# A change to a kernel

A Trainium2 kernel in raw Bass. Each change is traced through the code before it is run; then its result is given, and at the end why.

## The inputs

From the reference program:

~~~python
D_MODEL = 2048
BATCH = 1
SEQ = 512
DEPTH = 1
DEC_BATCH = 8
DEC_SEQ = 8
PAST_LEN = 1024
PAGE_SIZE = 128
HEAD_DIM = 128
POOL_WINDOWS = (2, 4, 8, 16)
POOL_GROUPS = len(POOL_WINDOWS)
POOL_GROUP_WIDTH = D_MODEL // 16
POOL_WIDTH = POOL_GROUPS * POOL_GROUP_WIDTH
POOL_STATE = max(POOL_WINDOWS) - 1
FOX_HEADS = D_MODEL // 256
FOX_WIDTH = FOX_HEADS * HEAD_DIM
MEM_HEADS = 4
MEM_WIDTH = MEM_HEADS * HEAD_DIM
N_MEM = 256
N_BRANCH = 3
IN_COLS = POOL_WIDTH + 3 * FOX_WIDTH + FOX_HEADS + MEM_WIDTH + N_BRANCH * D_MODEL
Q_BLOCK = 128
FORGET_BIAS = 3.0
PEER_HEADS = 8
PEER_N_KEYS = 128
PEER_N_EXPERTS = PEER_N_KEYS * PEER_N_KEYS
PEER_KEY_DIM = 256
PEER_HALF = PEER_KEY_DIM // 2
PEER_TOPK = 16
PEER_BLOCK = 128
RMS_EPS = 1e-6
kernel_name = "pool_fox_mem_peer_hybrid_step"
F32 = jnp.float32
~~~

The reference program's inputs, by name, type and shape:

~~~text
x_prompt: float32 [1, 512, 2048]
x_sample: float32 [8, 8, 2048]
cache_k: float32 [1, 80, 128, 8, 128]
cache_v: float32 [1, 80, 128, 8, 128]
cache_logf: float32 [1, 80, 128, 8]
state_pool: float32 [1, 8, 15, 512]
cache_mem_k: float32 [1, 8, 256, 4, 128]
cache_mem_v: float32 [1, 8, 256, 4, 128]
page_table: int32 [8, 8]
mem_prompt: float32 [1, 256, 2048]
norm_mix_g: float32 [1, 2048]
w_in: float32 [1, 2048, 10248]
b_f: float32 [1, 8]
pool_w: float32 [1, 4, 128, 128]
pool_scale: float32 [1, 512]
mem_norm_g: float32 [1, 2048]
w_mem_k: float32 [1, 2048, 512]
w_mem_v: float32 [1, 2048, 512]
w_up_pool: float32 [1, 512, 2048]
w_up_fox: float32 [1, 1024, 2048]
w_up_mem: float32 [1, 512, 2048]
w_out: float32 [1, 2048, 2048]
norm_ffn_g: float32 [1, 2048]
w_peer_q: float32 [1, 2048, 2048]
peer_subkeys: float32 [1, 8, 2, 128, 128]
peer_u: float32 [1, 16384, 2048]
peer_v: float32 [1, 16384, 2048]
norm_final_g: float32 [2048]
~~~

## The kernel

This version passes the check below. Parts that the changes do not touch are left out, as marked.

~~~python
import numpy as np
from contextlib import ExitStack
import concourse.bass as bass
from concourse import mybir
F32, F32R, I32, U32 = mybir.dt.float32, mybir.dt.float32r, mybir.dt.int32, mybir.dt.uint32
ACT, ALU, AX = mybir.ActivationFunctionType, mybir.AluOpType, mybir.AxisListType
D = 2048
P = 128
KC = D // P
T_P, T_S = 512, 64
T = T_P + T_S
DB, DT = 8, 8
FOX, MEM, HD = 8, 4, 128
N_MEM = 256
PAGES, PAGE = 8, 128
# ... lines 16 to 21 left out
PH, PK, PTOP, NKEY = 8, 16, 16, 128
NEXP = PH * PTOP
N_EXPERTS = NKEY * NKEY
NTILE = N_EXPERTS // P
GRP = 8
TB, TPB = T - P, T_P - P
ND = TB - P
NB = 4
COLS, ROWS = [ND, 0, P, 2 * P], [P, P, P, ND - 2 * P]
# ... lines 31 to 34 left out
RING_K, RING_V = 6, 5
WARM_OUT = 22
BASE = 16512
O_IDENT, O_SMALL, O_MKT, O_MVTOK, O_GB, O_ATT, O_Z, O_R1 = 0, 512, 1536, 5632, 9728, 17920, 27168, 103200
O_X1 = O_ATT
O_CAUS, O_LF, O_CP, O_CS, O_CNT = O_ATT, O_ATT + 512, O_ATT + 2816, O_ATT + 4864, O_ATT + 8992
O_R2, O_W = O_R1 + KC * T * 4, O_R1 + 2 * KC * T * 4
O_R1T, O_R2T, O_ZT = O_R1 + KC * TB * 4, O_R2 + KC * TB * 4, O_Z + NZ * TB * 4
def build(nc, a):
    ctx = ExitStack()
    def at(name, shape, dtype, offset):
        return nc.alloc_sbuf_tensor_at(name, shape, dtype, offset=BASE + offset)
    live = []
    def sem(name):
        live.append(nc.alloc_semaphore(name=name))
        return live[-1]
    def recycle(keep=()):
        nc.clear_and_free_semaphores([x for x in live if x not in keep])
        live[:] = list(keep)
        nc.all_engine_barrier()
# ... lines 55 to 60 stand in the diff
        ident = at("ident", [P, P], F32, O_IDENT)
        small = at("small", [P, 64], F32, O_SMALL)
        b_f, pool_scale = small[0:FOX, 0:1], small[:, 4:8]
        ss, ms, rstd = small[:, 8:13], small[:, 16:21], small[:, 24:29]
        ss_m, ms_m, rstd_m = small[:, 32:34], small[:, 36:38], small[:, 40:42]
# ... lines 66 to 74 left out
        acc = ctx.enter_context(nc.psum_tensor("acc", [P, 2, 2, 512], F32))
        tps = ctx.enter_context(nc.psum_tensor("tps", [P, 4, 512], F32))
        def stream_sems(tag):
            return dict(loaded=[sem(f"{tag}_w_loaded{k}") for k in range(4)], hi=sem(f"{tag}_hi_ready"), lo=sem(f"{tag}_lo_ready"),
                        mm=sem(f"{tag}_half_done"), act=sem(f"{tag}_act_drained"))
        def load_half(sp, q, j, rows):
            if j >= 4:
                sp.wait_ge(q["mm"], j - 3)
            sp.dma_start(raw[:, j % 4, :], rows).then_inc(q["loaded"][j % 4], 16)
        def hi_half(act, q, j):
            act.wait_ge(q["loaded"][j % 4], 16 * (j // 4 + 1))
# ... lines 86 to 89 left out
        def multiply_half(pe, q, par, h, x_hi, x_lo, cn, out, before=None):
            for c in range(8):
                cc = 8 * h + c
                if before:
                    before(cc)
                dst, first, last_c = out(cc)
                wh, wl = (w[:, 2 * par + h, c * P:(c + 1) * P] for w in (w_hi, w_lo))
                for p_, (l_, r_) in enumerate(((wh, x_hi), (wh, x_lo), (wl, x_hi))):
                    last = nc.tensor.matmul(dst, l_, r_[:, cc, 0:cn], start=(cc == first and p_ == 0), stop=(cc == last_c and p_ == 2))
# ... lines 99 to 101 left out
        def mem_norm_programs(load, x_of, x_hi, x_lo, stat, xn, ahead):
            ss_, ms_, r_ = stat
# ... lines 104 to 106 left out
            def turned(b, g):
                return (acc[:, g // 2, g % 2, :] if b else tps[:, g, :]).rearrange("p (c t) -> p c t", c=4)
            def on_sp(sp):
                sp.dma_start(x_of(0), load(0)).then_inc(s_x[0], 16)
                sp.dma_start(g_row[:], a["mem_norm_g"].rearrange("(o d) -> o d", o=1).to_broadcast([P, D])).then_inc(s_g, 16)
                for dst, name in ((ident[:], "ident"), (pool_scale, "pool_scale"), (b_f, "b_f")):
                    sp.dma_start(dst, a[name]).then_inc(s_g, 16)
# ... lines 114 to 128 left out
            def on_dve(dve):
                def norm(b):
# ... lines 131 to 133 left out
                    nc.vector.reciprocal(r_[:, b:b + 1], ms_[:, b:b + 1]).then_inc(s_r, 1)
                    dve.wait_ge(s_r, b + 1)
                    nc.vector.scalar_tensor_tensor(out=xn[:, b, :], in0=x_of(b), scalar=r_[:, b:b + 1], in1=g_row[:],
# ... lines 137 to 202 left out
        with nc.Block() as block:
# ... lines 204 to 219 left out
            def _(act):
# ... lines 221 to 230 left out
                def hi_out(b):
                    n, c0 = X_ROWS[b], X_AT[b] - P
                    for g in range(2 if b else 4):
                        act.wait_ge(s_tp, 4 * b + g + 1)
                        dst = x_t[:, 4 * g:4 * g + 4, c0:c0 + n] if b else xf_hi[:, 4 * g:4 * g + 4, :]
                        nc.scalar.activation(dst, tps[:, g, 0:4 * n].rearrange("p (c t) -> p c t", c=4), ACT.Copy).then_inc(s_xh, 1)
                def drain_mem(n):
                    act.wait_ge(q["mm"], 2 * n + 2)
                    nc.scalar.activation(mkv_t[:, n, :], acc[:, n % 2, 0, 0:N_MEM], ACT.Copy).then_inc(q["act"], 1)
# ... lines 240 to 297 left out
            def _(pe):
# ... lines 299 to 313 left out
                for n in range(NM):
                    for h in range(2):
# ... lines 316 to 318 left out
                        multiply_half(pe, q, n % 2, h, mn_hi, mn_lo, N_MEM, lambda cc: (acc[:, n % 2, 0, 0:N_MEM], 0, KC - 1),
                                      before=(lambda cc: pe.wait_ge(s_mlo, 5 + cc // 4)) if n == 0 else None)
# ... lines 321 to 344 left out
        place = [O_Z + 49664]
        def then(name, shape, dtype):
            size = int(np.prod(shape[1:])) * 4
            t_ = at(name, shape, dtype, place[0])
            place[0] += (size + 31) // 32 * 32
            return t_
# ... lines 351 to 362 left out
        place = [O_Z]
# ... lines 364 to 367 left out
        place = [O_Z + 8 * TB * 4]
# ... lines 369 to 371 left out
        TOP_AT = place[0]
# ... lines 373 to 385 left out
        s_nc, s_nr, s_h0, s_h0t, s_h0c = (sem(f"first_norm_{x}") for x in ("chain", "root", "rows", "transposed", "copied"))
# ... lines 387 to 425 left out
        with nc.Block() as block:
            @block.sync
            def _(sp):
# ... lines 429 to 432 left out
                for k in (2, 3, 0, 1):
                    sp.wait_ge(s_used, max(j for j in range(2 * NA) if j % 8 == k) + 1)
                    sp.dma_start(raw[:, k, :], half_rows("w_z", 2 * U0 + k)).then_inc(q1["loaded"][k], 16)
# ... lines 436 to 459 left out
            def _(act):
# ... lines 461 to 476 left out
                def place_z(g):
# ... lines 478 to 480 left out
                    for s, (name, n) in enumerate(stripes_of(g)):
                        if name == "w_z":
                            dst = k_first[:, n - K0, :] if K0 <= n < V0 else z_first[:, n, :]
# ... lines 484 to 562 left out
            def _(dve):
# ... lines 564 to 571 left out
                def windows(g, w):
                    src, sh, lo = fa, 1, 1
                    while sh < w:
                        dst = fb if src is not fb else fc
# ... lines 576 to 596 left out
                def summed():
# ... lines 598 to 603 left out
                def negmax(p):
                    nk = P if UNITS0[p][0] == "fox" else N_MEM
                    dve.wait_ge(S0["logits"], p + 1)
                    nc.vector.reduce_max(stat_f[:, p % 2:p % 2 + 1], tps[:, p % 2, 0:nk], AX.X).then_inc(S0["max"], 1)
# ... lines 608 to 616 left out
                def drain_head(p):
                    kind, h = UNITS0[p]
                    dve.wait_ge(S0["weighted"], p + 1)
                    nc.vector.tensor_copy(b_first[:, (4 if kind == "fox" else 12) + h, :], tps[:, 3, 0:P]).then_inc(S0["drained"], 1)
# ... lines 621 to 666 left out
                for n in range(KC):
                    dve.wait_ge(s_used, 2 * (OUT_A + n) + 2)
                    dst = x1_first[:, n * P:(n + 1) * P]
                    nc.vector.tensor_tensor(dst, ring4(n, 1), dst, ALU.add).then_inc(s_oadd, 1)
                dve.wait_ge(s_osq, KC)
                nc.vector.reduce_sum(fs[:, 16:17], fs[:, 0:KC], AX.X).then_inc(s_nc, 1)
# ... lines 673 to 689 left out
            def _(pe):
                def one(i, x, out, before=None, rows=False):
                    for h in range(2):
                        j = 2 * i + h
                        pe.wait_ge(s_al[j % 8], 16 * (j // 8 + 1))
                        for c in range(8):
# ... lines 696 to 698 left out
                            dst, first, last_c = out(cc)
                            l_, r_ = w_a[:, j % 8, c * P:(c + 1) * P], x[:, cc, :]
                            if rows:
                                l_, r_ = r_, l_
# ... lines 703 to 738 left out
                def logits(p):
                    kind, h = UNITS0[p]
# ... lines 741 to 755 left out
                def weigh(p):
                    kind, h = UNITS0[p]
# ... lines 758 to 781 left out
                def turn_m(n):
# ... lines 783 to 785 left out
                    nc.tensor.transpose(tps[:, 2 + n % 2, 0:P], m_tok[:, n % 2, :], ident[:]).then_inc(s_mtp, 1)
# ... lines 787 to 841 left out
        O_TMP = O_Z + 15 * TB * 4
        place = [O_TMP]
# ... lines 844 to 857 left out
        place = [TOP_AT]
# ... lines 859 to 867 left out
        place = [O_R2T]
# ... lines 869 to 913 left out
        with nc.Block() as block:
# ... lines 915 to 920 left out
            def _(pool):
# ... lines 922 to 931 left out
                cells = route_dram.rearrange("(q p j c) o -> q p j (c o)", q=8, p=P, c=512)
# ... lines 933 to 1030 left out
            def _(dve):
                link = linker(dve, s_un)
                pick = linker(dve, s_tk)
# ... lines 1034 to 1044 left out
                def windows(g, w):
                    src, sh, lo = source[g]
                    while sh < w:
                        dst = ub if src is not ub else uc
# ... lines 1049 to 1081 left out
                def summed():
# ... lines 1083 to 1169 left out
            def _(pe):
# ... lines 1171 to 1174 left out
                def one(i, s):
                    for h in range(2):
# ... lines 1177 to 1179 left out
                        multiply_half(pe, q1, s % 2, h, x_hi, x_lo, TB, lambda cc: (acc[:, s % 2, 0, 0:TB], 0, KC - 1),
                                      before=x_ready if isinstance(i, int) and 2 * i + s == 0 else None)
# ... lines 1182 to 1198 left out
        O_K = O_R2 + 4 * FOX * HD * 4
# ... lines 1200 to 1251 left out
        place = [O_K + RING_K * 4096]
# ... lines 1253 to 1265 left out
        PAIRS, QUADS = DB // 2, DB // 4
# ... lines 1267 to 1270 left out
        def keys(c, n):
            kind, _, i = units[c][n]
# ... lines 1273 to 1308 left out
        S = {c: {x: sem(f"att_{w}_{x}") for x in ("logits", "max", "negmax", "exps", "recips", "probs", "weighted", "drained")}
             for c, w in (("p", "prompt"), ("s", "sample"))}
# ... lines 1311 to 1328 left out
        with nc.Block() as block:
# ... lines 1330 to 1337 left out
            def _(pool):
                def place_q(u):
                    nb, nh, q0, dst = (2, FOX, Q0, qz) if u < PAIRS else (4, MEM, QM0, qzm)
# ... lines 1341 to 1362 left out
            def _(dve):
# ... lines 1364 to 1394 left out
                def drain(n):
                    kind, h, i = units["p"][n]
# ... lines 1397 to 1418 left out
            def _(act):
# ... lines 1420 to 1432 left out
                def copy_turned(c, n, g):
# ... lines 1434 to 1439 left out
                    dst = pt_p[:, n % 2] if c == "p" else pt_s[:]
                    nch = min(4, chunks(c, n) - 4 * g)
                    rows = min(P, keys(c, n) - 4 * g * P)
                    nc.scalar.activation(dst[0:rows, 4 * g:4 * g + nch, 0:P], tbank[0:rows, 0:nch * P].rearrange("p (c t) -> p c t", c=nch),
                                         ACT.Copy).then_inc(s_tc, 1)
                def place_result(u):
                    kind, g, _ = units["s"][u]
# ... lines 1447 to 1473 left out
            def _(pe):
                def make_logits(n):
                    kind, h, i = units["p"][n]
# ... lines 1477 to 1508 left out
                def keys_pair(u, k):
# ... lines 1510 to 1513 left out
                    if k < 0:
                        for b in range(2):
                            for g in range(2):
                                r0, half = b * 64 + 32 * g, slice(32 * g, 32 * g + 32)
                                dst = s_logits[2][r0:r0 + 32, 0:T_S]
# ... lines 1519 to 1554 left out
                def weigh(n):
                    kind, h, i = units["p"][n]
# ... lines 1557 to 1566 left out
                def values_item(item):
# ... lines 1568 to 1587 left out
                    for hh in range(FOX):
                        r0, q0, c0 = b * 64 + hh * DT, 32 * (hh % 4), (2 * b + hh // 4) * HD
                        if k >= 0:
                            l_, r_ = pt_s[:, k, r0:r0 + 32], v_ring[:, j % RING_V, hh * HD:(hh + 1) * HD]
                        else:
                            l_, r_ = pt_s[0:64, PAGES, r0:r0 + 32], v_tok[0:64, 3, hh * HD:(hh + 1) * HD]
# ... lines 1594 to 1646 left out
        O_T = O_X1 + NB * D * 4
        x1 = at("x1", [P, NB, D], F32, O_X1)
# ... lines 1649 to 1664 left out
        with nc.Block() as block:
            @block.sync
            def _(sp):
                for j in range(2 * KC):
                    load_half(sp, q3, j, half_rows("w_up", j))
                for j in range(4):
                    sp.wait_ge(q3["mm"], 2 * KC - 3 + j)
                    sp.dma_start(raw[:, j, :], half_rows("w_out", j)).then_inc(q4["loaded"][j], 16)
# ... lines 1673 to 1675 left out
            def _(pool):
# ... lines 1677 to 1686 left out
                for b in range(NB):
                    pool.dma_start(x1[0:ROWS[b], b, :], a["x"][P + COLS[b]:P + COLS[b] + ROWS[b], :]).then_inc(s_xl, 16)
# ... lines 1689 to 1694 left out
            def _(act):
# ... lines 1696 to 1701 left out
                def squares(n):
                    if n == 4:
                        act.wait_ge(s_gt, 1)
                        nc.scalar.activation(g_col[:], acc[:, 0, 1, 0:KC], ACT.Copy).then_inc(s_gc, 1)
# ... lines 1706 to 1727 left out
                for n in range(KC):
# ... lines 1729 to 1731 left out
                    nc.scalar.activation(mo[:, n % 2, :], acc[:, n % 2, 0, 0:TB], ACT.Copy).then_inc(q4["act"], 1)
# ... lines 1733 to 1739 left out
            def _(dve):
# ... lines 1741 to 1760 left out
                def added(n):
# ... lines 1762 to 1764 left out
                    dst = x1[:, 0:3, n * P:(n + 1) * P]
                    nc.vector.tensor_tensor(dst, tps[:, n % 4, 0:3 * P].rearrange("p (b t) -> p b t", b=3), dst, ALU.add)
                    dst = x1[0:ROWS[3], 3, n * P:(n + 1) * P]
                    nc.vector.tensor_tensor(dst, tps[0:ROWS[3], n % 4, 3 * P:4 * P], dst, ALU.add).then_inc(s_oa, 1)
# ... lines 1769 to 1798 left out
            def _(pe):
                for n in range(KC):
                    par = n % 2
                    def before(cc):
# ... lines 1803 to 1817 left out
                for n in range(KC):
                    for h in range(2):
# ... lines 1820 to 1826 left out
                        if n == 6 and h == 1:
                            pe.wait_ge(s_gf, 32)
                            nc.tensor.transpose(acc[:, 0, 1, 0:KC], g_rows[:], ident[0:KC, 0:KC]).then_inc(s_gt, 1)
                        multiply_half(pe, q4, n % 2, h, m_hi, m_lo, TB, lambda cc: (acc[:, n % 2, 0, 0:TB], 0, KC - 1),
                                      before=(lambda cc: pe.wait_ge(s_ml, cc + 1)) if n == 0 else None)
# ... lines 1832 to 1845 left out
        def split_hi(act, i, s, q):
            for h in range(2):
                j = 2 * s + h
                act.wait_ge(q["loaded"][j % 4], 16 * (i + j // 4 + 1))
                act.wait_ge(q["mm"], 4 * i + j + 1)
                nc.scalar.activation(slot(j)[0], raw[:, j % 4, :], ACT.Copy).then_inc(q["hi"], 1)
        def split_lo(dve, i, s, q):
            for h in range(2):
                j = 2 * s + h
                dve.wait_ge(q["hi"], 4 * i + j + 1)
                hi, lo = slot(j)
                nc.vector.tensor_tensor(lo, raw[:, j % 4, :], hi.bitcast(F32), ALU.subtract).then_inc(q["lo"], 1)
        def multiply_table(par, h, cn, q, before=None):
# ... lines 1859 to 1866 left out
        def first_halves(sp, name, q, behind=None, halves=0):
            for n in range(4):
# ... lines 1869 to 1871 left out
                sp.dma_start(raw[:, j, :], half_rows(name, j)).then_inc(q["loaded"][j], 16)
# ... lines 1873 to 1877 left out
        eidx = at("eidx", [P, NB, NEXP], I32, O_MKT)
        route = at("route", [P, NB, NEXP], I32, O_MKT + NB * NEXP * 4)
        gate = at("gate", [P, NB, NEXP], F32, O_MKT + 2 * NB * NEXP * 4)
# ... lines 1881 to 1886 left out
        place = [O_X1]
# ... lines 1888 to 1897 left out
        place = [O_X1 + 3 * D * 4]
# ... lines 1899 to 1903 left out
        wide, used = (then(x, [P, NB, PTOP], F32) for x in ("mask_wide", "mask_used"))
# ... lines 1905 to 1909 left out
        place = [O_T + 8192]
# ... lines 1911 to 1921 left out
        q7 = stream_sems("peerv")
# ... lines 1923 to 1933 left out
        O_EARLY = O_ZT - 4 * ND * 4
        assert place[0] <= O_EARLY
        early_t = at("early_tiles", [P, 2, 2, ND], F32, O_EARLY)
# ... lines 1937 to 1992 left out
        def table_u_sync(sp):
            def subkeys(h):
                sp.dma_start(sk[:, h % 2], a["subkeys"][:, 2 * h:2 * h + 2, :]).then_inc(s_skl[h % 2], 16)
            def half(j, k):
                kind, n = stripe(j // 2)
                row = (2 * n + j % 2) * P
                sp.dma_start(raw[:, k, :], a["w_pq" if kind == "q" else "w_peer_u"][row:row + P, :]).then_inc(q6["loaded"][k], 16)
# ... lines 2000 to 2012 left out
            with sp.Fori(U_IN * PH // 2, NTILE // 2) as i:
                for k in range(4):
                    sp.wait_ge(q6["lo"], 4 * i + k + 2 * NQ - 3)
                    sp.dma_start(raw[:, k, :], w[bass.ds((4 * i + k) * P, P), :]).then_inc(q6["loaded"][k], 16)
# ... lines 2017 to 2019 left out
            for t_ in range(2):
                sp.wait_ge(s_st[t_], 16)
                sp.dma_start(early_t[:, t_, 0, :], acts_dram[t_]).then_inc(s_early, 16)
                sp.dma_start(early_t[:, t_, 1, :], early_cells[t_]).then_inc(s_early, 16)
        def table_u_gpsimd(pool):
            def scatter(x):
# ... lines 2026 to 2030 left out
                pool.indirect_dma_start(route_dram, bass.IndirectOffsetOnAxis(ap=route[0:ROWS[b], b, n:n + 1], axis=0),
                                        gsum[0:ROWS[b], h % SUMS, b - 1, n % PTOP:n % PTOP + 1], None).then_inc(s_sct, 16)
            def gather(q):
                kind, n = order[q]
# ... lines 2035 to 2044 left out
                pool.indirect_dma_start(ring[q % NROW][:], None, a[table], bass.IndirectOffsetOnAxis(ap=at_, axis=0)).then_inc(s_gat[q % NROW], 16)
            for b in range(NB):
                pool.dma_start(x1_dram[COLS[b]:COLS[b] + ROWS[b], :], x1[0:ROWS[b], b, :]).then_inc(s_park, 16)
            x = q = 0
            for half in range(2 * NS_):
                asked = sum(at_ <= half for at_ in ask_at)
                if half and (q < asked or x < scatters_by(half)):
                    pool.wait_ge(q6["mm"], 4 + half)
# ... lines 2053 to 2060 left out
        def table_u_scalar(act):
            def drain_q(s, n):
# ... lines 2063 to 2066 left out
                nc.scalar.activation(qp[:, n % 2, :], acc[:, s % 2, 0, 0:TB], ACT.Copy).then_inc(q6["act"], 1)
            def drain_u(s, tile):
# ... lines 2069 to 2072 left out
                nc.scalar.activation(a_out[:, par, :], acc[:, s % 2, 0, 0:ND], ACT.Gelu).then_inc(q6["act"], 1)
                act.wait_ge(q6["act"], s + 3)
                act.dma_start(acts_dram[tile], a_out[:, par, :]).then_inc(s_st[par], 16)
            def copy_scores(h):
# ... lines 2077 to 2081 left out
                for g in range(2):
                    act.wait_ge(s_sco, 2 * h + g + 1)
                    nc.scalar.activation(sc[:, 2 * g:2 * g + 2].rearrange("p b l k -> p (b l k)"), acc[:, g, 1, :], ACT.Copy).then_inc(s_cop, 1)
# ... lines 2085 to 2096 left out
            for s in range(NS_ + 1):
# ... lines 2098 to 2101 left out
                if s == NS_:
                    for k in range(2):
                        act.wait_ge(q7["loaded"][k], 16)
                        act.wait_ge(q6["mm"], 2 * (NS_ - 2) + 6)
                        nc.scalar.activation(slot(k)[0], raw[:, k, :], ACT.Copy).then_inc(s_vhi, 1)
                if s:
                    kind, n = stripe(s - 1)
# ... lines 2109 to 2116 left out
            for s in range(2):
                act.wait_ge(s_st[s], 16 * NTILE // 2)
        def table_u_vector(dve):
# ... lines 2120 to 2151 left out
            def number(h):
                link(nc.vector.scalar_tensor_tensor(out=eid_f[:], in0=part[:, 0], scalar=float(NKEY), in1=part[:, 1], op0=ALU.mult, op1=ALU.add))
                nc.vector.tensor_copy(eidx[:, :, 16 * h:16 * h + 16], eid_f[:]).then_inc(s_num, 1)
# ... lines 2155 to 2169 left out
            def add_same(h, part_no):
# ... lines 2171 to 2182 left out
                if part_no == 2:
                    dve.sem_inc(s_head, 1)
            def add_last(k):
# ... lines 2186 to 2191 left out
                if k == h - 1:
                    dve.sem_inc(s_head, 1)
# ... lines 2194 to 2214 left out
            def row(q):
                kind, n = order[q]
# ... lines 2217 to 2236 left out
            for b in range(NB):
                nc.vector.tensor_scalar(diag[:, b, :], ident[:], rstd2[:, b:b + 1], None, ALU.mult).then_inc(s_nd, 1)
# ... lines 2239 to 2241 left out
            for s in range(NS_):
                if s:
                    split_lo(dve, s // 2, s % 2, q6)
                if s == 1:
                    dve.wait_ge(s_nlo, KC)
                    nc.vector.scalar_tensor_tensor(out=hrow, in0=x1[:, 0, :], scalar=rstd2[:, 0:1], in1=g_row[:],
# ... lines 2248 to 2267 left out
            nc.vector.tensor_tensor(wts[:], dots[:], gate[:, 0, :], ALU.mult).then_inc(s_ulast, 1)
        def table_u_tensor(pe):
            def one(s):
                for h in range(2):
# ... lines 2272 to 2274 left out
                    multiply_table(s % 2, h, TB if stripe(s)[0] == "q" else ND, q6)
            def scores(h):
# ... lines 2277 to 2280 left out
                for b in range(NB):
                    for p in range(2):
                        c0 = b % 2 * 256 + p * NKEY
                        last = nc.tensor.matmul(acc[:, b // 2, 1, c0:c0 + NKEY], qp[:, p, COLS[b]:COLS[b] + P], sk[:, h % 2, p, :],
# ... lines 2285 to 2287 left out
            def turn_chunk(c):
                if c >= 4:
                    pe.wait_ge(s_nlo, c - 3)
                for b in range(NB):
                    if c == 0:
                        pe.wait_ge(s_nd, b + 1)
                    last = nc.tensor.matmul(tps[:, c % 4, COLS[b]:COLS[b] + ROWS[b]], x1[0:ROWS[b], b, c * P:(c + 1) * P],
                                            diag[0:ROWS[b], b, 0:ROWS[b]], start=True, stop=True)
# ... lines 2296 to 2301 left out
            pe.sem_inc(q6["mm"], 4)
            pe.sem_inc(q6["act"], 2)
            turn_chunk(0)
            turn_chunk(1)
            for h in range(2):
                multiply_table(0, h, TB, q6, before=lambda cc: first_stripe(h, cc))
            for g in range(PH):
# ... lines 2309 to 2313 left out
                with pe.Fori(GROUP // 2 * g + 2, GROUP // 2 * (g + 1)) as i:
                    for s in range(2):
                        for h in range(2):
# ... lines 2317 to 2319 left out
                            multiply_table(s, h, ND, q6)
            with pe.Fori(GROUP // 2 * PH, NS_ // 2) as i:
                for s in range(2):
                    for h in range(2):
# ... lines 2324 to 2326 left out
                        multiply_table(s, h, ND, q6)
        q7["dve"] = sem("peerv_out_added")
        s_ulast = sem("weights_done")
        def behind_table_u(eng, stored=False):
            eng.wait_ge(q6["mm"], 2 * NS_ + 4)
            eng.wait_ge(s_ulast, 1)
            if stored:
# ... lines 2334 to 2349 stand in the diff
        s_hd, s_he = sem("first_odd_product"), sem("first_even_product")
        s_first, s_clr = [sem(f"first_tiles_loaded{k}") for k in range(GRP // 2)], sem("out_cleared")
        s_vgat = [sem(f"v_row_gathered{k}") for k in range(2)]
        s_vused, s_stg, s_ptick = sem("v_row_used"), sem("v_index_staged"), sem("v_tick")
        s_q0, s_m0, s_t0, s_r0, s_y0 = (sem(f"first_final_{x}") for x in ("squared", "mean", "root", "rstd", "normed"))
        s_yf = sem("first_y_stored")
# ... lines 2356 to 2368 stand in the diff
            def halves(i, k):
                sp.wait_ge(q7["lo"], 4 * i + k - 3)
                sp.dma_start(raw[:, k, :], w[bass.ds((4 * i + k) * P, P), :]).then_inc(q7["loaded"][k], 16)
            sp.dma_start(x1[:, 0, :], x1_dram[COLS[0]:COLS[0] + P, :]).then_inc(s_xback, 16)
            sp.dma_start(g_row[:], a["norm_final_g"].rearrange("(o d) -> o d", o=1).to_broadcast([P, D])).then_inc(s_g3, 16)
# ... lines 2374 to 2379 stand in the diff
                    if k % 2:
                        tile_of(i, k // 2)
            with sp.Fori((NTILE - GRP) // 2, NTILE // 2) as i:
                for k in range(4):
                    halves(i, k)
            sp.wait_ge(s_y0, 1)
            sp.dma_start(a["y"][0:P, :], x1_first[:]).then_inc(s_yf, 16)
        def table_v_gpsimd(pool):
            behind_table_u(pool, stored=True)
            pool.sem_inc(s_vused, 2)
            pool.sem_inc(s_hl, 2)
            def product(tile, par, loads):
                pool.wait_ge(s_ag[par], 32 * loads)
                pool.wait_ge(s_hl, tile + 1)
                nc.gpsimd.tensor_tensor(hf[:, par, :], ag[:, par, 0, :], ag[:, par, 1, :], ALU.mult).then_inc(s_hm, 1)
            def gather(n, s):
                nc.gpsimd.tensor_copy(stage_e[:, s, 0:1], eidx[:, 0, bass.ds(n, 1)] if not isinstance(n, int) else eidx[:, 0, n:n + 1]).then_inc(s_stg, 1)
                pool.wait_ge(s_stg, n + 1)
                pool.sem_inc(s_ptick, 1)
                pool.indirect_dma_start(ring_v[:, s, :], None, a["peer_v"],
                                        bass.IndirectOffsetOnAxis(ap=stage_e[:, s, 0:1], axis=0)).then_inc(s_vgat[s], 16)
            for t_ in range(2, GRP, 2):
                pool.wait_ge(s_first[t_ // 2], 32)
                nc.gpsimd.tensor_tensor(out_t[:, t_, :], out_t[:, t_, :], out_t[:, GRP + t_, :], ALU.mult).then_inc(s_he, 1)
            for s in range(2):
                gather(s, s)
            pool.wait_ge(s_hd, GRP // 2 + 1)
            pool.wait_ge(s_he, GRP // 2 - 1)
            pool.sem_inc(s_hm, GRP)
            for k in (2, 3, 0, 1):
# ... lines 2410 to 2415 stand in the diff
                    if build:
                        product(2 * i + s + GRP, s, i + 1)
                    pool.wait_ge(s_vused, n + 1)
# ... lines 2419 to 2429 stand in the diff
                    if s == 0 and between:
                        split(i, 1)
                        between()
                        before(i, s, par, j, build, first)
                    else:
                        before(i, s, par, j, build, first)
                        if s == 0 or ahead:
                            split(i, s + 1)
                    after(i, s, par, j, build)
            if start:
                body(0, 0, 0, between=start)
                with eng.Fori(1, GRP // 2) as j:
                    body(0, 0, j)
# ... lines 2443 to 2448 stand in the diff
            last = GRP * (NG // 2 - 1)
            beside(0)
            with eng.Fori(0, GRP // 2) as j:
                body(last, 0, j)
            beside(1)
            with eng.Fori(0, GRP // 2 - 1) as j:
                body(last + GRP // 2, 1, j, build=False)
            beside(2)
            body(last + GRP // 2, 1, GRP // 2 - 1, build=False, ahead=False)
        def slot_of(s, par, j):
            return bass.ds(GRP * (1 - par) + 2 * j + s, 1)
        def round_tile(act, tile, par, dst):
            act.wait_ge(s_hm, tile + 1)
            nc.scalar.activation(dst, hf[:, par:par + 1, :], ACT.Copy).then_inc(s_hh, 1)
        def table_v_scalar(act):
            behind_table_u(act)
            act.sem_inc(q7["hi"], 2)
            for t_ in range(GRP):
                act.wait_ge(*((s_hd, t_ // 2 + 2) if t_ % 2 else (s_he, t_ // 2) if t_ else (s_hd, 1)))
                nc.scalar.activation(t_hi[:, t_:t_ + 1, :], out_t[:, t_:t_ + 1, :], ACT.Copy).then_inc(s_hh, 1)
            def before(i, s, par, j, build, first):
                if build:
                    act.wait_ge(q7["mm"], 4 * first + 4)
                    round_tile(act, 2 * i + s + GRP, s, t_hi[:, slot_of(s, par, j), :])
            def beside(n):
                if n == 0:
                    nc.scalar.activation(tps[:].rearrange("p a c -> p (a c)"), x1_first[:], ACT.Square, accum_out=ss2[:, 4:5]).then_inc(s_q0, 1)
# ... lines 2476 to 2482 stand in the diff
                nc.vector.tensor_tensor(dst, hf[:, par:par + 1, :], hi.bitcast(F32), ALU.subtract).then_inc(s_hl, 1)
            behind_table_u(dve, stored=True)
            dve.sem_inc(q7["lo"], 2)
            def first_rest(t_):
                dve.wait_ge(s_hh, t_ + 1)
# ... lines 2488 to 2494 stand in the diff
                dve.wait_ge(s_first[t_ // 2], 32)
                nc.vector.tensor_tensor(out_t[:, t_, :], out_t[:, t_, :], out_t[:, GRP + t_, :], ALU.mult).then_inc(s_hd, 1)
# ... lines 2497 to 2502 stand in the diff
                if build:
                    sl = slot_of(s, par, j)
                    rest(2 * i + s + GRP, s, t_lo[:, sl, :], t_hi[:, sl, :])
                dve.wait_ge(s_vgat[s], 16 * i + 16)
                dve.wait_ge(s_vused, 2 * i + s + 2)
                w = wts[:, bass.ds(2 * i + s, 1)] if not isinstance(i, int) else wts[:, 2 * i + s:2 * i + s + 1]
                nc.vector.scalar_tensor_tensor(out=x1[:, 0, :], in0=ring_v[:, s, :], scalar=w, in1=x1[:, 0, :],
                                               op0=ALU.mult, op1=ALU.add).then_inc(s_vused, 1)
# ... lines 2511 to 2518 stand in the diff
                elif n == 2:
                    dve.wait_ge(s_t0, 1)
                    nc.vector.reciprocal(rstd2[:, 4:5], ms2[:, 4:5]).then_inc(s_r0, 1)
                    dve.wait_ge(s_g3, 16)
# ... lines 2523 to 2529 stand in the diff
            pe.sem_inc(q7["dve"], 4)
            def half(gg, par, j, s, h, as_they_come=False):
                n = 2 * KC * gg + KC * par + 4 * j + 2 * s + h
                pe.wait_ge(q7["lo"], n + 1)
                pe.wait_ge(q7["dve"], n + 1)
                if not as_they_come:
                    pe.wait_ge(s_hl, 2 * GRP * gg + GRP * par + GRP + 1)
                for c in range(GRP):
                    if as_they_come:
                        pe.wait_ge(s_hl, c + 3)
                    elif c == GRP - 1:
                        pe.wait_ge(s_hl, 2 * GRP * gg + GRP * par + GRP + 2)
# ... lines 2542 to 2548 stand in the diff
            for s, h in QUARTERS:
                half(0, 0, 0, s, h, as_they_come=(s, h) == (0, 0))
            with pe.Fori(1, GRP // 2) as j:
                for s, h in QUARTERS:
                    half(0, 0, j, s, h)
# ... lines 2554 to 2564 stand in the diff
                table_u_sync(sp)
                table_v_sync(sp)
            @block.gpsimd
            def _(pool):
                table_u_gpsimd(pool)
                table_v_gpsimd(pool)
# ... lines 2571 to 2575 left out
            def _(dve):
                table_u_vector(dve)
                table_v_vector(dve)
            @block.tensor
            def _(pe):
                table_u_tensor(pe)
# ... lines 2582 to 2587 stand in the diff
        s_ft, s_fadd, s_fsq, s_fms, s_frt, s_frs, s_fy = (sem(f"final_{x}") for x in (
            "transposed", "added", "squared", "mean", "root", "rstd", "normed"))
        s_back = [sem(f"x1_reloaded{k}") for k in range(2)]
        FINAL = [(x1[:, 0, :], P, P + COLS[0])] + [(x1[0:ROWS[b], b, :], ROWS[b], P + COLS[b]) for b in (1, 2, 3)]
        s_ys = [sem(f"y_stored{k}") for k in range(2)]
        with nc.Block() as block:
            @block.sync
            def _(sp):
                for b in (1, 2):
                    sp.dma_start(x1[:, b, :], x1_dram[COLS[b]:COLS[b] + P, :]).then_inc(s_back[b - 1], 16)
                for n, (_, r, row) in enumerate(FINAL):
# ... lines 2599 to 2603 left out
            @block.tensor
            def _(pe):
                for b in range(1, 4):
                    for g in range(4):
                        n = 4 * (b - 1) + g
# ... lines 2609 to 2616 stand in the diff
                for n, (x_, r, _) in enumerate(FINAL):
                    if n:
                        act.wait_ge(s_fadd, 4 * n)
                        act.wait_ge(s_fsq, n)
                    nc.scalar.activation(sq[0:r], x_, ACT.Square, accum_out=fin[0:r, 0, n:n + 1]).then_inc(s_fsq, 1)
                    act.wait_ge(s_fms, n + 1)
                    nc.scalar.activation(fin[0:r, 1, n:n + 1], fin[0:r, 1, n:n + 1], ACT.Sqrt).then_inc(s_frt, 1)
# ... lines 2624 to 2630 stand in the diff
                        dve.wait_ge(s_ft, 4 * (b - 1) + g + 1)
                        nc.vector.tensor_tensor(dst, tps[0:r, g, :], dst, ALU.add).then_inc(s_fadd, 1)
                def mean(n):
                    r = FINAL[n][1]
                    dve.wait_ge(s_fsq, n + 1)
                    nc.vector.tensor_scalar(fin[0:r, 1, n:n + 1], fin[0:r, 0, n:n + 1], 1.0 / D, EPS, ALU.mult, ALU.add).then_inc(s_fms, 1)
                def norm(n):
                    x_, r, _ = FINAL[n]
# ... lines 2639 to 2643 left out
                    nc.vector.scalar_tensor_tensor(out=y[0:r, n % 2, :], in0=x_, scalar=fin[0:r, 2, n:n + 1], in1=g_fin[0:r],
# ... lines 2645 to 2663 left out
def _expert_stripes(v):
    return np.ascontiguousarray(v.reshape(NTILE // GRP, GRP, P, KC, P).transpose(0, 3, 2, 1, 4)).reshape(NTILE // GRP * KC * P, GRP * P)
def _constants():
    ident = np.eye(P, dtype=np.float32)
# ... lines 2668 to 2679 left out
    return {
        "ident": ident, "negsel_p": negsel_p, "negsel_s": negsel_s.reshape(DB * FOX, DB, FOX * DT),
# ... lines 2682 to 2687 left out
def kernel(**inputs):
# ... lines 2689 to 2698 left out
    w_z = np.concatenate([cols["q"], cols["qm"], cols["k"], cols["v"], cols["u"], cols["f"], np.zeros((D, P - FOX), np.float32)], axis=1)
    w_gate = cols["g"].reshape(D, 3, KC, P).transpose(0, 2, 1, 3).reshape(D, 3 * D)
    arrays = {
# ... lines 2702 to 2704 left out
        "w_mem": _half_stripes(np.concatenate([g["w_mem_k"][0], g["w_mem_v"][0]], axis=1)),
        "w_up": _half_stripes(np.concatenate([g["w_up_pool"][0], g["w_up_fox"][0], g["w_up_mem"][0]], axis=0)),
# ... lines 2707 to 2735 left out
    def rows(z_part, t0, t1):
        return np.ascontiguousarray(z_part[:, :, t0:t1].transpose(2, 1, 0)).reshape(t1 - t0, -1)
# ... lines 2738 to 2748 left out
~~~

## The check

Each version is built for the chip and then run in the instruction-level simulator with its race detector on. The run must end, and the outputs must be finite and agree with the reference within bounds. A version can fail by a data race, a semaphore race, a deadlock, NaN or inf, wrong values, a read of memory that it has not written, or a refusal by the build. The simulator fills memory that was never written with NaN and refuses most reads of bytes that still belong to an earlier tile. The race detector takes semaphore waits and drains, with what follows from them, as order. Queue order serves between TensorE's matmuls and transposes, except in the row-tile case below; on another engine it does not order a compute instruction's write after an earlier compute instruction's read, whatever the distance. It also counts as data races, when nothing orders them, two engines on one PSUM bank and 32-partition quadrant, reads included; two matmuls from different row tiles of one tiling mode into one bank and quadrant; and two Pool instructions in which different Q7 cores both read or both write the same 16 partitions, the cores being counted from each operand's start partition. A wait on an engine's compute instruction covers its earlier compute instructions. Most reads of SBUF or PSUM bytes last written under another tensor's name are refused, padding included.

## Change 1, to the kernel above

~~~diff
--- before.py
+++ after.py
@@ -55,6 +55,7 @@
     with ctx:
         gates_dram = nc.dram_tensor("gates_scratch", [NGATE, P, TB], F32, kind="Internal").ap()
         acts_dram = nc.dram_tensor("activations_scratch", [NTILE, P, ND], F32, kind="Internal").ap()
+        last8_dram = nc.dram_tensor("last_tokens_scratch", [3, 8, P], I32, kind="Internal").ap()
         x1_dram = nc.dram_tensor("x1_scratch", [TB, D], F32, kind="Internal").ap()
         mem_dram = nc.dram_tensor("mem_scratch", [P, 2048], F32, kind="Internal").ap()
         route_dram = nc.dram_tensor("routes_scratch", [N_EXPERTS * ND, 1], F32, kind="Internal").ap()
@@ -2334,16 +2335,29 @@
                 for k in range(2):
                     eng.wait_ge(s_st[k], 16 * NTILE // 2)
         s_g3, s_b3 = sem("final_g_loaded"), sem("x1_block3_reloaded")
+        VTOK = 8
+        NV = ND - VTOK
         NG = NTILE // GRP
-        t_hi = at("tile_hi", [P, 2 * GRP, ND], F32R, O_R1)
-        t_lo = at("tile_lo", [P, 2 * GRP, ND], F32R, O_R1 + 2 * GRP * ND * 4)
+        NR = P // VTOK
+        t_hi = at("tile_hi", [P, 2 * GRP, NV], F32R, O_R1)
+        t_lo = at("tile_lo", [P, 2 * GRP, NV], F32R, O_R1 + 2 * GRP * ND * 4)
         ring_v = at("ring_v", [P, 2, D], F32, O_R1 + 4 * GRP * ND * 4)
-        out_t = at("out_t", [P, KC, ND], F32, O_T)
+        out_t = at("out_t", [P, KC, NV], F32, O_T)
         O_AG = O_T + KC * ND * 4
-        ag = at("act_and_gate", [P, 2, 2, ND], F32, O_AG)
-        hf = at("tile_full", [P, 2, ND], F32, O_AG + 4 * ND * 4)
+        ag = at("act_and_gate", [P, 2, 2, NV], F32, O_AG)
+        hf = at("tile_full", [P, 2, NV], F32, O_AG + 4 * ND * 4)
         stage_e = at("expert_stage", [P, 2, 8], I32, O_AG + 6 * ND * 4)
         assert O_AG + 6 * ND * 4 + 64 <= O_EARLY
+        row8 = at("rows_of_last_tokens", [P, D], F32, O_R1 + 4 * GRP * ND * 4 + 2 * D * 4)
+        sum8 = at("sum_of_last_tokens", [P, D], F32, O_R1 + 4 * GRP * ND * 4 + 3 * D * 4)
+        place = [O_T + KC * NV * 4]
+        e8, r8 = (then(x, [P, VTOK], I32) for x in ("last_experts", "last_routes"))
+        g8, a8, w8 = (then(x, [P, VTOK], F32) for x in ("last_gates", "last_acts", "last_weights"))
+        pick = then("last_token_of_row", [P, ROWS[3]], F32)
+        stage_8 = then("last_expert_stage", [P, 8], I32)
+        assert place[0] <= O_AG
+        s_8st, s_8ld, s_8a, s_8w, s_8sg, s_8tick, s_8gat, s_8used, s_8pick, s_8sum = (sem(f"last_tokens_{x}") for x in (
+            "stored", "loaded", "acts", "weights", "staged", "tick", "gathered", "used", "pick", "summed"))
         s_xback = sem("x1_last_reloaded")
         s_ag = [sem(f"act_and_gate_loaded{k}") for k in range(2)]
         s_hm, s_hh, s_hl = sem("tile_product"), sem("tile_hi_ready"), sem("tile_lo_ready")
@@ -2356,13 +2370,13 @@
         def table_v_sync(sp):
             w = a["w_peer_v"]
             def load_tile(tile, par):
-                sp.dma_start(ag[:, par, 0, :], acts_dram[bass.ds(tile, 1), :, :].rearrange("o p t -> p (o t)")).then_inc(s_ag[par], 16)
-                sp.dma_start(ag[:, par, 1, :], route_dram.rearrange("(n t) o -> n (t o)", t=ND)[bass.ds(tile * P, P), :]).then_inc(s_ag[par], 16)
+                sp.dma_start(ag[:, par, 0, :], acts_dram[bass.ds(tile, 1), :, 0:NV].rearrange("o p t -> p (o t)")).then_inc(s_ag[par], 16)
+                sp.dma_start(ag[:, par, 1, :], route_dram.rearrange("(n t) o -> n (t o)", t=ND)[bass.ds(tile * P, P), 0:NV]).then_inc(s_ag[par], 16)
             behind_table_u(sp, stored=True)
             cells = route_dram.rearrange("(n p t) o -> n p (t o)", p=P, t=ND)
             for k in range(1, GRP // 2):
-                sp.dma_start(out_t[:, 2 * k:2 * k + 2, :], acts_dram[2 * k:2 * k + 2].rearrange("n p t -> p n t")).then_inc(s_first[k], 16)
-                sp.dma_start(out_t[:, GRP + 2 * k:GRP + 2 * k + 2, :], cells[2 * k:2 * k + 2].rearrange("n p t -> p n t")).then_inc(s_first[k], 16)
+                sp.dma_start(out_t[:, 2 * k:2 * k + 2, :], acts_dram[2 * k:2 * k + 2, :, 0:NV].rearrange("n p t -> p n t")).then_inc(s_first[k], 16)
+                sp.dma_start(out_t[:, GRP + 2 * k:GRP + 2 * k + 2, :], cells[2 * k:2 * k + 2, :, 0:NV].rearrange("n p t -> p n t")).then_inc(s_first[k], 16)
             def tile_of(i, k):
                 sp.wait_ge(s_hm, 2 * i + k + GRP - 1)
                 load_tile(2 * i + k + GRP, k)
@@ -2374,6 +2388,12 @@
             sp.dma_start(x1[0:ROWS[3], 3, :], x1_dram[COLS[3]:COLS[3] + ROWS[3], :]).then_inc(s_b3, 16)
             load_tile(GRP, 0)
             load_tile(GRP + 1, 1)
+            last8 = slice(ROWS[3] - VTOK, ROWS[3])
+            for k, x_ in enumerate((eidx, route, gate.bitcast(I32))):
+                sp.dma_start(last8_dram[k], x_[last8, 3, :]).then_inc(s_8st, 16)
+            sp.wait_ge(s_8st, 48)
+            for k, x_ in enumerate((e8, r8, g8.bitcast(I32))):
+                sp.dma_start(x_[:], last8_dram[k].rearrange("t (j k) -> (t j) k", k=VTOK)).then_inc(s_8ld, 16)
             with sp.Fori(1, (NTILE - GRP) // 2) as i:
                 for k in range(4):
                     halves(i, k)
@@ -2410,6 +2430,11 @@
                 if k == 0:
                     pool.wait_ge(s_hl, 2 + GRP)
                 nc.gpsimd.memset(out_t[:, 4 * k:4 * k + 4, :], 0.0).then_inc(s_clr, 1)
+            def last_gather(k):
+                nc.gpsimd.tensor_copy(stage_8[:, 0:1], e8[:, k:k + 1] if isinstance(k, int) else e8[:, bass.ds(k, 1)]).then_inc(s_8sg, 1)
+                pool.wait_ge(s_8sg, k + 1)
+                pool.sem_inc(s_8tick, 1)
+                pool.indirect_dma_start(row8[:], None, a["peer_v"], bass.IndirectOffsetOnAxis(ap=stage_8[:, 0:1], axis=0)).then_inc(s_8gat, 16)
             def rows(i, build):
                 for s in range(2):
                     n = 2 * i + s
@@ -2419,11 +2444,27 @@
                     gather(n, s)
             for s in range(2):
                 product(s + GRP, s, 1)
-            with pool.Fori(1, (NTILE - GRP) // 2) as i:
+            rows(1, True)
+            pool.wait_ge(s_8ld, 48)
+            for k in range(VTOK):
+                pool.indirect_dma_start(a8[:, k:k + 1], None, acts_dram.rearrange("n p (t o) -> (n p t) o", o=1), bass.IndirectOffsetOnAxis(ap=r8[:, k:k + 1], axis=0)).then_inc(s_8a, 16)
+            pool.wait_ge(s_8a, 16 * VTOK)
+            nc.gpsimd.tensor_tensor(w8[:], a8[:], g8[:], ALU.mult).then_inc(s_8w, 1)
+            last_gather(0)
+            with pool.Fori(2, GRP) as i:
+                rows(i, True)
+            with pool.Fori(1, NG // 2 - 1) as gg:
+                pool.wait_ge(s_8used, gg)
+                last_gather(gg)
+                with pool.Fori(0, GRP) as j:
+                    rows(GRP * gg + j, True)
+            pool.wait_ge(s_8used, VTOK - 1)
+            last_gather(VTOK - 1)
+            with pool.Fori(GRP * (NG // 2 - 1), (NTILE - GRP) // 2) as i:
                 rows(i, True)
             with pool.Fori((NTILE - GRP) // 2, NEXP // 2) as i:
                 rows(i, False)
-        def sweep(eng, before, split, after, beside, start=None):
+        def sweep(eng, before, split, after, beside, start, each_group):
             def body(first, par, j, build=True, ahead=True, between=None):
                 i = first + j
                 for s in range(2):
@@ -2443,6 +2484,7 @@
                 with eng.Fori(0, GRP // 2) as j:
                     body(GRP // 2, 1, j)
             with eng.Fori(1 if start else 0, NG // 2 - 1) as gg:
+                each_group(gg)
                 for par in range(2):
                     with eng.Fori(0, GRP // 2) as j:
                         body(GRP * gg + GRP // 2 * par, par, j)
@@ -2476,7 +2518,7 @@
                 elif n == 1:
                     act.wait_ge(s_m0, 1)
                     nc.scalar.activation(ms2[:, 4:5], ms2[:, 4:5], ACT.Sqrt).then_inc(s_t0, 1)
-            sweep(act, before, lambda i, s: split_hi(act, i, s, q7), lambda *_: None, beside, lambda: None)
+            sweep(act, before, lambda i, s: split_hi(act, i, s, q7), lambda *_: None, beside, lambda: None, lambda gg: None)
         def table_v_vector(dve):
             def rest(tile, par, dst, hi):
                 dve.wait_ge(s_hh, tile + 1)
@@ -2488,7 +2530,7 @@
                 nc.vector.tensor_tensor(t_lo[:, t_:t_ + 1, :], out_t[:, t_:t_ + 1, :], t_hi[:, t_:t_ + 1, :].bitcast(F32), ALU.subtract).then_inc(s_hl, 1)
             dve.wait_ge(s_early, 64)
             for t_ in range(2):
-                nc.vector.tensor_tensor(out_t[:, t_, :], early_t[:, t_, 0, :], early_t[:, t_, 1, :], ALU.mult).then_inc(s_hd, 1)
+                nc.vector.tensor_tensor(out_t[:, t_, :], early_t[:, t_, 0, 0:NV], early_t[:, t_, 1, 0:NV], ALU.mult).then_inc(s_hd, 1)
             first_rest(0)
             first_rest(1)
             for t_ in range(3, GRP, 2):
@@ -2497,6 +2539,10 @@
                 first_rest(t_ - 1)
                 first_rest(t_)
             def sums_cleared():
+                nc.vector.memset(sum8[:], 0.0)
+                nc.vector.memset(pick[:], 0.0).then_inc(s_8used, 1)
+                dve.wait_ge(s_8used, 1)
+                nc.vector.reduce_sum(pick[:, ROWS[3] - VTOK:ROWS[3]], ident[:].rearrange("p (t j) -> p t j", j=NR), AX.X).then_inc(s_8pick, 1)
                 dve.wait_ge(s_clr, 4)
                 dve.wait_ge(s_xback, 16)
             def after(i, s, par, j, build):
@@ -2511,8 +2557,23 @@
                 for h in range(2):
                     dve.wait_ge(q7["mm"], 4 * i + 2 * s + h + 5)
                     dst = out_t[:, bass.ds(4 * j + 2 * s + h, 1), :] if not isinstance(j, int) else out_t[:, 4 * j + 2 * s + h:4 * j + 2 * s + h + 1, :]
-                    nc.vector.tensor_tensor(dst, acc[:, s, h:h + 1, 0:ND], dst, ALU.add).then_inc(q7["dve"], 1)
+                    nc.vector.tensor_tensor(dst, acc[:, s, h:h + 1, 0:NV], dst, ALU.add).then_inc(q7["dve"], 1)
+            def last_row(k):
+                dve.wait_ge(s_8w, 1)
+                dve.wait_ge(s_8gat, 16 * k)
+                dve.wait_ge(s_8used, k)
+                w = w8[:, k - 1:k] if isinstance(k, int) else w8[:, bass.ds(k - 1, 1)]
+                nc.vector.scalar_tensor_tensor(out=sum8[:], in0=row8[:], scalar=w, in1=sum8[:], op0=ALU.mult, op1=ALU.add).then_inc(s_8used, 1)
             def beside(n):
+                if n == 0:
+                    last_row(VTOK - 1)
+                if n == 1:
+                    last_row(VTOK)
+                if n == 2:
+                    dve.wait_ge(s_8sum, 1)
+                    dve.wait_ge(s_b3, 16)
+                    x3 = x1[0:ROWS[3], 3, :]
+                    nc.vector.tensor_tensor(x3, tps[0:ROWS[3]].rearrange("p a c -> p (a c)"), x3, ALU.add)
                 if n == 0:
                     dve.wait_ge(s_q0, 1)
                     nc.vector.tensor_scalar(ms2[:, 4:5], ss2[:, 4:5], 1.0 / D, EPS, ALU.mult, ALU.add).then_inc(s_m0, 1)
@@ -2523,7 +2584,7 @@
                     dve.wait_ge(s_r0, 1)
                     nc.vector.scalar_tensor_tensor(out=x1_first[:], in0=x1_first[:], scalar=rstd2[:, 4:5], in1=g_row[:],
                                                    op0=ALU.mult, op1=ALU.mult).then_inc(s_y0, 1)
-            sweep(dve, lambda *_: None, lambda i, s: split_lo(dve, i, s, q7), after, beside, sums_cleared)
+            sweep(dve, lambda *_: None, lambda i, s: split_lo(dve, i, s, q7), after, beside, sums_cleared, last_row)
         def table_v_tensor(pe):
             behind_table_u(pe)
             pe.sem_inc(q7["mm"], 4)
@@ -2542,7 +2603,7 @@
                     wh, wl = (w[:, c * P:(c + 1) * P] for w in slot(2 * s + h))
                     t_ = GRP * par + c
                     for p_, (l_, r_) in enumerate(((wh, t_hi), (wh, t_lo), (wl, t_hi))):
-                        last = nc.tensor.matmul(acc[:, s, h, 0:ND], l_, r_[:, t_, :], start=(c == 0 and p_ == 0),
+                        last = nc.tensor.matmul(acc[:, s, h, 0:NV], l_, r_[:, t_, :], start=(c == 0 and p_ == 0),
                                                 stop=(c == GRP - 1 and p_ == 2))
                 last.then_inc(q7["mm"], 1)
             QUARTERS = ((0, 0), (0, 1), (1, 0), (1, 1))
@@ -2554,11 +2615,24 @@
             with pe.Fori(0, GRP // 2) as j:
                 for s, h in QUARTERS:
                     half(0, 1, j, s, h)
-            with pe.Fori(1, NG // 2) as gg:
+            with pe.Fori(1, NG // 2 - 1) as gg:
                 for par in range(2):
                     with pe.Fori(0, GRP // 2) as j:
                         for s, h in QUARTERS:
                             half(gg, par, j, s, h)
+            with pe.Fori(0, GRP // 2) as j:
+                for s, h in QUARTERS:
+                    half(NG // 2 - 1, 0, j, s, h)
+            for j in range(GRP // 2):
+                if j == 2:
+                    pe.wait_ge(s_8used, VTOK + 1)
+                    pe.wait_ge(s_8pick, 1)
+                    pe.wait_ge(s_q0, 1)
+                    for g in range(4):
+                        last = nc.tensor.matmul(tps[0:ROWS[3], g, :], pick[:], sum8[:, 512 * g:512 * (g + 1)], start=True, stop=True)
+                    last.then_inc(s_8sum, 1)
+                for s, h in QUARTERS:
+                    half(NG // 2 - 1, 1, j, s, h)
         with nc.Block() as block:
             @block.sync
             def _(sp):
@@ -2582,6 +2656,7 @@
                 table_v_tensor(pe)
         recycle(keep=[s_g3, s_b3, s_yf])
         g_fin = g_row
+        NEW = [0, P, P, ROWS[3] - VTOK]
         y = at("y", [P, 2, D], F32, O_R1)
         sq = at("squares", [P, D], F32, O_R1 + 16384)
         fin = at("fin", [P, 3, 8], F32, O_R1 + 24576)
@@ -2609,8 +2684,8 @@
                         if n >= 4:
                             pe.wait_ge(s_fadd, n - 3)
                         for c in range(4):
-                            last = nc.tensor.transpose(tps[0:ROWS[b], g, c * P:(c + 1) * P],
-                                                       out_t[:, 4 * g + c, COLS[b]:COLS[b] + ROWS[b]], ident[:])
+                            last = nc.tensor.transpose(tps[0:NEW[b], g, c * P:(c + 1) * P],
+                                                       out_t[:, 4 * g + c, COLS[b]:COLS[b] + NEW[b]], ident[:])
                         last.then_inc(s_ft, 1)
             @block.scalar
             def _(act):
@@ -2624,7 +2699,7 @@
             @block.vector
             def _(dve):
                 def add(b):
-                    r = ROWS[b]
+                    r = NEW[b]
                     dve.wait_ge({1: s_back[0], 2: s_back[1], 3: s_b3}[b], 16)
                     for g in range(4):
                         dst = x1[0:r, b, g * 512:(g + 1) * 512]
~~~

### Trace

1. The hunks in order.
- `last8_dram` [3, 8, 128] I32, new DRAM scratch.
- `VTOK` = 8, `NV` = 320 − 8 = 312, `NR` = 16; `t_hi`, `t_lo`, `out_t`, `ag`, `hf` narrow to `NV`; new `row8`, `sum8`, `e8`, `r8`, `g8`, `a8`, `w8`, `pick`, `stage_8`; ten semaphores `s_8*`.
- SP tile loads sliced to `0:NV`.
- SP: rows 56 to 63 of block 3 of `eidx`, `route`, `gate` go through `last8_dram` into `e8`, `r8`, `g8` (`s_8st`, `s_8ld`).
- Pool: `last_gather`; gathers into `a8`; product `w8`; the `rows` loop is split; `sweep` gains `each_group`.
- ACT: empty `each_group`.
- DVE: `early_t` sliced; memsets of `sum8` and `pick`; `reduce_sum` into `pick`; `acc` sliced; `last_row`; an add of `tps[0:64]` into `x3` in `beside(2)`.
- PE: `acc` sliced; last group peeled; four matmuls `pick` × `sum8` into `tps[0:64, g]`.
- Final block: `NEW` = [0, 128, 128, 56] replaces `ROWS`.

2. Placement. `ROWS` = [128, 128, 128, 64], `NG` = 16. `then` starts at `O_T` + 16·312·4 = `O_T` + 19968. Five tiles of 32 B, `pick` 256 B and `stage_8` 32 B make 448 B, so the end is `O_T` + 20416 ≤ `O_AG` = `O_T` + 20480, and the assert holds. `row8` starts at `O_R1` + 40960 + 16384 = `O_R1` + 57344, directly after `ring_v`; `sum8` ends at `O_R1` + 73728 = `O_W` exactly. `y`, `sq`, `fin` lie below `O_R1` + 24672. Each new tile is first written under its own name: DMA, memset, copy or, for `w8`, the product. Whether older users of those bytes are finished at `behind_table_u` is in lines left out.

3. Do the indices match? `last8_dram[k]` is [t, 128]; "(t j) k" puts token t, experts 8j to 8j+7, on partition 16t + j. `route` addresses `route_dram` cells as expert·`ND` + token (view "(n t) o", t=`ND`). `acts_dram` flattened "(n p t)" has the same index with expert = 128n + p. `a8` is therefore the activation of that expert for dense token 312 + t. `pick[p, 56+t]` = Σ_j `ident[p, 16t+j]` = 1 for p//16 = t, zero elsewhere, so the matmul sums 16 partitions into row 56 + t and writes zero into rows 0 to 55. How `route` treats repeated experts (`add_same`) is in lines left out.

4. SP round trip. `sp.wait_ge(s_8st, 48)` takes the full count of three stores before the reloads, and Pool takes `s_8ld` ≥ 48, also the full count. `acts_dram` is complete through `behind_table_u(pool, stored=True)`. `w8` follows `s_8a` ≥ 128, the full count of eight gathers; both orders close on these waits.

5. Do the Pool loops cover i once? `rows(1)`, then 2..7, then gg = 1..6 gives 8..55, then `Fori(56, 60)` and `Fori(60, 64)`. All of 1..63 appear in order.

6. Counting `s_8used`. The `pick` memset gives 1; `last_row(k)` raises it to k + 1. `last_row(k)` waits `s_8gat` ≥ 16k, which is gather k − 1, and uses `w8[:, k-1]`; gather k − 1 uses `e8[:, k-1]`, so they match. DVE calls k = 1..6 in `each_group`, 7 in `beside(0)`, 8 in `beside(1)`; the end value is 9 = `VTOK + 1`, which PE waits for before reading `sum8`. `dve.wait_ge(s_8used, k)` orders each accumulation after the previous one and after the memsets.

7. Is `row8` free when the next gather overwrites it? Gather gg must follow the read by `last_row(gg)`, which completes at `s_8used` = gg + 1. The line is `pool.wait_ge(s_8used, gg)`. For gg = 1 the value 1 comes from the memset alone; for gg = 3 the value 3 means `last_row(2)` only; the last wait is ≥ 7 where `last_row(7)` gives 8. The explicit wait is one short on every trip.

8. Does another wait close the gap? In `rows`, `pool.wait_ge(s_vused, n + 1)` precedes `gather(n, s)`. Before `last_gather(1)` Pool has run i = 7, s = 1: n = 15, wait `s_vused` ≥ 16. With the preset 2, DVE's row m raises `s_vused` to m + 3 (it waits ≥ m + 2 first), so 16 is row 13, DVE i = 6. `last_row(1)` stands at the head of gg = 1, before DVE i = 8, after row 15. The product waits reach less far: tile 2·7 + 1 + 8 = 23 waits `s_hl` ≥ 24; with preset 2 and eight `first_rest`, `rest` of tile T gives T + 3, so 24 is tile 21, DVE i = 6. Neither covers `last_row(1)`. For gg = 6 Pool knows DVE i = 46 and `last_row(6)` comes before i = 48; for gather 7 Pool knows i = 54 and `last_row(7)` comes before i = 56. The gap is the same on all seven trips.

9. What follows from the gap. The DMA of gather 1 writes `row8` with no order against DVE's read in `last_row(1)`. It is also unordered against gather 0: Pool never waits on `s_8gat`, and DVE first waits on it in `last_row(1)`. The Trainium skill, "DMA: Bandwidth & Descriptors", states that two DMAs on one queue are not ordered and that only the completion semaphore orders them. The write-after-write on `row8` is met at gather 1 on every schedule. The rewrite of `stage_8` by the copy in `last_gather(1)`, against gather 0's read of its offsets, lacks the same order, and that copy is issued before the DMA.

10. Semaphore side. With gathers 0 and 1 unordered, `s_8gat` ≥ 16 could be met by a mix of both; the same page warns about this for two DMAs on one semaphore. That wait is DVE's, at i = 8, while Pool issues `last_gather(1)` once DVE has passed i = 6, so the memory conflict normally comes earlier.

11. Deadlock? For k ≥ 2, DVE `last_row(k)` needs gather k − 1, which Pool issues after i = 8(k−1) − 1 and `s_8used` ≥ k − 1, both earlier; gather 0 is issued after Pool's i = 1. `last_row(8)` in `beside(1)` needs gather 7, issued before Pool's i = 56. PE at j = 2 (i = 62) needs `s_8used` = 9, given before DVE i = 60; DVE `beside(2)` before i = 63 needs `s_8sum`, given at i = 62. No cycle forms.

12. PSUM. ACT's `Square` writes all of `tps` in `beside(0)`; `pe.wait_ge(s_q0, 1)` puts the four matmuls after it. Each output is 512 fp32, one bank, with `start=True`. DVE reads after `s_8sum`, with one PSUM input. The final transposes follow `recycle`'s barrier. Block 3 reads `out_t` columns 256..311, within `NV`, and the add into `x3` waits `s_b3` ≥ 16, so these hold.

13. Weighing. Layout, indices, loop coverage and PSUM order hold on the printed lines. The one fault is `pool.wait_ge(s_8used, gg)`, one short because the memset already counts 1. It leaves `row8` and `stage_8` rewritten with no order after gather 0 and the DVE read, independent of timing. A semaphore report on `s_8gat` ranks second, and wrong values from using the wrong row rank third, since they show only at the end. The run is expected to stop at `last_gather(1)` with a data race.

Verdict before the run: it fails with a data race (chance of passing: 4 in 100).

### Result

The version failed with a data race.

~~~text
RaceCondition: Single-core race (core 0)
READ(rows_of_last_tokens_18755) without proper synchronization with prior op WRITE(rows_of_last_tokens_18755) that updates last_tokens_gathered to 32, but this READ only waited on last_tokens_gathered >= 16 since its last clear or decrement (24 increments before that are not counted). The prior op is SDMA packets on SWDGE queue 0 (qPoolDynamic) engines 0,1,2,3,4,5,6,7,8,9,10,11,12,13,14,15 (#953 on engine 0).
Prior Instruction I-21744 :  PL DMACopy out=[dt.float32@rows_of_last_tokens_18755_set:[[2048, 128], [1, 2048]]] in=[dt.float32@in_peer_v_set:[[2048, 16384], [1, 2048]], dt.int32@last_expert_stage_18763_set:[[8, 128], [1, 1]], R[Pool_last_index_21742]] queue=qPoolDynamic mode=Copy oob_is_err=True cce_op=AluOpType.bypass single_packet=False ant_dge_precooked=False  update:S[last_tokens_gathered]+=16
Current Instruction I-26553 : DVE TensorScalarPtr out=[dt.float32@sum_of_last_tokens_18756_set:[[2048, 128], [1, 2048]]] in=[dt.float32@rows_of_last_tokens_18755_set:[[2048, 128], [1, 2048]], dt.float32@last_weights_18761_set:R[DVE_tmp_26558][[8, 128], [1, 1]], dt.float32@sum_of_last_tokens_18756_set:[[2048, 128], [1, 2048]]] op0=AluOpType.mult reverse0=False op1=AluOpType.add reverse1=False apply_transpose=False is_tensor_scalar_addr=False is_scalar_tensor_tensor=True is_tensor_tensor_scan=False negate_second_output=False  update:S[last_tokens_used]++1
~~~

## Trying a fix

Step 7 found it: the prior write, which takes `last_tokens_gathered` to 32, is gather 1, let through by the memset's count; the DVE read waiting for 16 is `last_row(1)`. Both Pool waits need one more count; the final wait before `last_gather(VTOK - 1)` has the same slip.

~~~diff
--- before.py
+++ after.py
@@ -2455,9 +2455,9 @@
                 rows(i, True)
             with pool.Fori(1, NG // 2 - 1) as gg:
-                pool.wait_ge(s_8used, gg)
+                pool.wait_ge(s_8used, gg + 1)
                 last_gather(gg)
                 with pool.Fori(0, GRP) as j:
                     rows(GRP * gg + j, True)
-            pool.wait_ge(s_8used, VTOK - 1)
+            pool.wait_ge(s_8used, VTOK)
             last_gather(VTOK - 1)
             with pool.Fori(GRP * (NG // 2 - 1), (NTILE - GRP) // 2) as i:
~~~

Gather k now follows `last_row(k)`, which waited for gather k − 1, so `row8`, `stage_8` and the count of `s_8gat` are ordered on all seven trips. `last_row(k)` needs only Pool rows through i = 8k − 1, issued before the new wait, so no cycle is seen. The remaining risk is a fault in the peeled last group or the final add, which the first run never reached. Chance of passing: 85 in 100.

The patched version passed the check.

The run bears out that the reported race is gone with the raised wait in the loop, and that the peeled last group and final add pass. The last raised wait closes the same gap at gather 7, by the counts of steps 7 and 8. The run did not test either wait alone, and the patched version was not run on a chip. The patch cures the fault, with the change kept whole. It gives up Pool's run-ahead at each trip: gather k and the `rows` behind it wait for `last_row(k)`. No other printed wait on `s_8used` is short.

## Why change 1 failed

The rule comes from the check: only semaphore waits and drains, with what follows from them, order a DMA write against a DVE read. Before the change there was no `row8`; `ring_v` was protected by `pool.wait_ge(s_vused, n + 1)`, which counts the preset 2, since row n − 2 leaves n + 1.

A chip would be harmed (not run): expert row k could be scaled by `w8[:, k - 1:k]`, or a mix of two rows read.

The trace in hindsight. Step 7 decided it; step 8's counts hold (16 is row 13, 24 is tile 21).

Step 13 is false in "expected to stop at `last_gather(1)`": the report came at the DVE read in `last_row(1)`. Step 13 is also false in "no order after gather 0", and step 9 in calling gather 1 and the `stage_8` rewrite unordered against gather 0. The Trainium skill, "DMA: Bandwidth & Descriptors", states that a DMA's semaphore increment lands only after every earlier write from that engine. Gather 0 is issued before `gather(13, 1)` on the same queue; DVE's row 13 waits for the full count of that later gather, over all 16 engines, and Pool waits for row 13 through `s_vused` ≥ 16 before `last_gather(1)`. So gather 0 has landed, with its offsets read and its count given, before `stage_8` and `row8` are written again, and the run reported neither conflict.

Step 10's mixed count is false for the same reason: gather 1's increments come after the increments that DVE's wait counted. Its "the memory conflict normally comes earlier" is false too, since the reported conflict follows DVE's wait.

Steps 2 and 3 left older users of the bytes and `add_same` to left-out lines; the patched version passed in the simulator with both as they stand.

To carry over. When a single gather buffer is handed back through a semaphore that a setup instruction also increments, count that increment: unless another wait already gives the order, the wait before refill k must be for at least the value left by the reader of fill k − 1, in the loop and in the peeled last trip.
